# A change to a kernel

A Trainium2 kernel in raw Bass. Each change is traced through the code before it is run; then its result is given, and at the end why.

## The inputs

From the reference program:

~~~python
D_MODEL = 2048
BATCH = 1
SEQ = 256
DEPTH = 1
D_MIX = D_MODEL
D_POOL = D_MIX // 4
D_HYENA = 3 * D_MIX // 8
D_GMLP = D_MIX - D_POOL - D_HYENA
POOL_WINDOWS = (2, 4, 8, 16)
N_POOL_GROUPS = len(POOL_WINDOWS)
POOL_GROUP_DIM = D_POOL // N_POOL_GROUPS
HYENA_GROUP_DIM = 128
N_HYENA_GROUPS = D_HYENA // HYENA_GROUP_DIM
FILTER_BANDS = 16
FILTER_EMB = 1 + 2 * FILTER_BANDS
FILTER_HIDDEN = 64
DECAY_TARGET = 1e-2
FAST_DECAY_PCT = 0.3
SLOW_DECAY_PCT = 1.5
CHUNK = 128
GMLP_HEAD_DIM = 128
N_GMLP_HEADS = D_GMLP // GMLP_HEAD_DIM
D_IN_PROJ = D_POOL + 3 * D_HYENA + 2 * D_GMLP
D_FF = 5632
CONV_WIDTH = 3
RMS_EPS = 1e-6
LN_EPS = 1e-5
CHUNK_2 = 64
N_MEM = 256
NORM_EPS = 1e-6
NEG_INF = -1e30
A_HEADS = 8
A_HEAD_DIM = 128
A_WIDTH = A_HEADS * A_HEAD_DIM
A_LEFT_CHUNKS = 8
A_BAND = (A_LEFT_CHUNKS + 1) * CHUNK_2
REL_CLIP = 128
B_HEADS = 16
B_HEAD_DIM = 64
B_WIDTH = B_HEADS * B_HEAD_DIM
DECAY_LORA = 64
ICLR_LORA = 64
GN_EPS = 64e-5
C_HEADS = 4
C_HEAD_DIM = 256
def setup_inputs(seed=0):
    out = dict(first_inputs(seed))
    for name, value in second_inputs(seed + 1).items():
        if name != "x":
            out[name + "_2"] = value
    return out
def setup_inputs(seed=0):
    import zlib
    import numpy as np
    out = dict(_drawn_inputs(seed))
    spreads = {}
    factors = {'pool_b': 5.084,
     'hy_short_b': 6.621,
     'hy_filt_freq1': 8.0,
     'hy_filt_freq2': 8.0,
     'gm_ln_g': 2.891,
     'gm_ln_b': 7.042,
     'ffn_conv_b': 4.235,
     'a_q_g_2': 8.0,
     'a_k_g_2': 8.0,
     'b_mu_w_2': 64.0,
     'b_k_k_2': 64.0,
     'b_k_a_2': 12.271,
     'b_ln_b_2': 22.113,
     'mem_norm_g_2': 8.0,
     'c_q_g_2': 8.0,
     'c_k_g_2': 8.0,
     'a_rel_bias_2': 8.0,
     'b_w2_2': 5.691,
     'b_ln_w_2': 4.678}
    for name, (base, spread) in spreads.items():
        noise = np.random.default_rng([zlib.crc32(name.encode()), seed]).standard_normal(out[name].shape)
        drawn = base * np.exp(spread * noise) if base else spread * noise
        out[name] = jnp.asarray(drawn.astype(out[name].dtype))
    for name, factor in factors.items():
        out[name] = (out[name] * factor).astype(out[name].dtype)
    return out
~~~

## The kernel

This version passes the check below. Parts that the changes do not touch are left out, as marked.

~~~python
from contextlib import ExitStack, contextmanager
from itertools import count
import numpy as np
import concourse.bass as bass
from concourse import mybir
ALU = mybir.AluOpType
ACT = mybir.ActivationFunctionType
F32 = mybir.dt.float32
F32R = mybir.dt.float32r
AX_X = mybir.AxisListType.X
P = 128
T = 256
D = 2048
KT = D // P
HY = 6
D_HY = HY * P
FF_TILES = 5632 // P
FF_HALF = FF_TILES // 2
CHUNK = 64
NCH = T // CHUNK
HEADS_A = 8
HEADS_C = 4
SUB = 8
NEG = -1e30
TWO_PI = 2.0 * np.pi
ROUND = float(1.5 * 2 ** 23)
PI_HI = 6.28125
PI_LO = float(np.float32(TWO_PI - PI_HI))
PI_CUT = 3.1415925
RING = 4
UK = 4
UN = 256
U_IN = 17 * 4
U_OUT = 8 * 4
U_UP = FF_HALF * 4
U_DOWN = 4 * 11
U_LORA = 4
U_RA = HEADS_A * 16
U_MEM = 8 * 4
U_C = HEADS_C * 8
U_MERGE = 8 * 18
UNITS = U_IN + U_OUT + 2 * (U_UP + U_DOWN) + U_LORA + U_RA + U_MEM + U_C + U_MERGE + U_OUT
PARAMS = [("norm_mix", 16), ("pool_b", 4), ("pool_scale", 4), ("hy_w", 54), ("hy_b", 18), ("hy_skip", 6),
# ... lines 44 to 46 left out
COL = {}
# ... lines 48 to 51 left out
NPAR = _at
MU_R, MU_K, MU_V, K_K, K_A, R_K, LN_W, LN_B, RW_COLS = 0, 1, 2, 3, 4, 5, 6, 7, 10
CONSTS = [("ident", 128), ("upper", 64), ("upper_in", 64), ("lower_in", 64), ("lower_out", 64), ("ident64", 64),
          ("upper_eq", 64), ("ones", 128), ("head_ones", 128), ("center", 128), ("eps6", 1), ("eps5", 1),
          ("eps_gn", 1), ("eps12", 1)]
CC = {}
# ... lines 58 to 61 left out
NCONST = _at
# ... lines 63 to 87 left out
    tt = np.linspace(0.0, 1.0, T, dtype=f32)[:, None]
# ... lines 89 to 102 left out
MEM_QUARTERS = ((0, 1), (2, 3), (), ())
MEM_SPLIT = ((), (), (0, 1), (2, 3))
class Counts:
    def __init__(self, eng):
        self.eng = eng
        self.base = {}
        self.extra = {}
    def next(self, key, by=1):
        self.extra[key] = self.extra.get(key, 0) + by
        return self.now(key)
    def now(self, key):
        return self.base.get(key, 0) + self.extra.get(key, 0)
    @contextmanager
# ... lines 116 to 118 left out
        before = {k: base.get(k, 0) + extra.get(k, 0) for k in keys}
# ... lines 120 to 128 left out
def build(nc, a):
    out_ap = a["out"]
    with ExitStack() as ctx:
        def sb(name, shape, dt=F32):
            return ctx.enter_context(nc.sbuf_tensor(name, shape, dt))
        def sem(name):
            return ctx.enter_context(nc.semaphore(name))
        banks = [ctx.enter_context(nc.psum_tensor(f"bank{i}", [P, 512], F32)) for i in range(8)]
# ... lines 137 to 147 left out
        placed = {}
        def place(name, shape, at, dt=F32):
            size = 4 * int(np.prod(shape[1:]))
            assert at + size <= usable, (name, at + size, usable)
            placed[name] = at + size
            return nc.alloc_sbuf_tensor_at(name, shape, dt, offset=arena_at + at)
        K = 1024
        spare = place("spare", [P, 8], 105 * K)
        y_hi = place("y_hi", [P, KT, T], 0, F32R)
        y_lo = place("y_lo", [P, KT, T], 16 * K, F32R)
        scratch = place("scratch", [P, KT, T], 0)
        root = place("root", [P, T], 103 * K)
        acc = place("acc", [P, 4, T], 99 * K)
        x0 = place("x0", [P, HY, T], 32 * K)
        z1 = place("z1", [P, HY, T], 38 * K)
        zv = place("zv", [P, HY, T], 44 * K)
        k_re = place("k_re", [P, 2, D_HY], 50 * K)
        k_im = place("k_im", [P, 2, D_HY], 56 * K)
        dft = place("dft", [P, 4, 2, T], 62 * K)
        decay = place("decay", [P, 2, D_HY], 70 * K)
        f_fwd = place("f_fwd", [P, 2, D_HY], 76 * K)
        f_bwd = place("f_bwd", [P, 2, D_HY], 82 * K)
        f_sum = place("f_sum", [P, 2, D_HY], 88 * K)
        feat = place("feat", [33, T], 94 * K)
        fw1 = place("fw1", [33, 64], 95 * K)
        fw2 = place("fw2", [64, 64], 95 * K + 256)
        fh = [place(f"fh{i}", [64, T], (96 + i) * K) for i in range(4)]
        fw3 = place("fw3", [64, 2 * D_HY], 16 * K)
        gv = place("gv", [P, HY, T], 70 * K)
        gu = place("gu", [P, HY, T], 76 * K)
        gsq = place("gsq", [P, HY, T], 82 * K)
        gvt = place("gvt", [P, 2, D_HY], 82 * K)
        zt = place("zt", [P, 2, D_HY], 88 * K)
        ws = place("ws", [P, HY, P], 94 * K)
        pw = place("pw", [P, 4, P], 97 * K)
        bs = place("bs", [P, HY, P], 99 * K)
        prod = [place(f"prod{i}", [P, 384], (38 + 6) * K + 1536 * i) for i in range(4)]
        mix = place("mix", [P, 2, T], 44 * K)
        PW = 272
# ... lines 187 to 213 left out
        BK = place("m_BK", [P, 2, NCH, CHUNK], at)
# ... lines 215 to 227 left out
        S = place("S", [P, 2, CHUNK], at)
        SA = place("SA", [P, 2, CHUNK], 19 * K)
# ... lines 230 to 271 left out
        bank_read = [sem(f"bank_read{i}") for i in range(4)]
        psum_for_dve = sem("psum_for_dve")
        psum_for_act = sem("psum_for_act")
        dve_for_pe = sem("dve_for_pe")
        act_for_pe = sem("act_for_pe")
        dve_for_act = sem("dve_for_act")
        act_for_dve = sem("act_for_dve")
        dve_step = sem("dve_step")
# ... lines 280 to 286 left out
        lora_in = sem("lora_in")
        even_kept = sem("even_kept")
        free_early = sem("free_early")
        free_inv = sem("free_inv")
        free_lora = sem("free_lora")
        free_mem = sem("free_mem")
        keys_ready = sem("keys_ready")
        head_sums = sem("head_sums")
        sums_read = sem("sums_read")
        qk_squared = sem("qk_squared")
        qk_sums = sem("qk_sums")
        bias_in = sem("bias_in")
        bias_used = sem("bias_used")
        hidden_ready = sem("hidden_ready")
        head_written = sem("head_written")
        merged_ready = sem("merged_ready")
        stored = sem("stored")
        FILTER_BANKS = (((3, 4), (5, 6)), ((7, 2), (3, 4)))
        PROJ = [banks[0], banks[1], banks[3], banks[4]]
        def p2(b):
            return PROJ[b][:, :].rearrange("p (s t) -> p s t", s=2)
        def col(name, i=0):
            return par[:, bass.ds(COL[name] + i, 1)]
        def con_(name):
            s, n = CC[name]
            return con[:, s:s + n]
        def by_parity(ap2d):
            return ap2d.rearrange("p (t e) -> p e t", e=2)
        def b4(bank):
            return banks[bank][:, :].rearrange("p (c t) -> p c t", c=4)
        HALVES = (slice(0, 64), slice(64, P))
        STATE = (4, 2)
        OUT = (3, 5)
        def b64(bank):
            return banks[bank][:, 0:NCH * CHUNK].rearrange("p (c t) -> p c t", c=NCH)
        def bcast(ap2d, n):
            return ap2d.unsqueeze(1).broadcast_to([P, n, ap2d.shape[1]])
# ... lines 324 to 326 left out
        def _(pool):
# ... lines 328 to 345 left out
            for c in range(4):
                cs = slice(4 * c, 4 * c + 4)
                pool.dma_start(memx[:, cs, :], a["memT"][:, cs, :]).then_inc(mem_in[c], 16)
        @block.tensor
        def _(pe):
            n = Counts(pe)
            slots = count()
            def mm(out, lhsT, rhs, start=True, stop=True):
                return pe.matmul(out, lhsT, rhs, start=start, stop=stop, skip_group_check=True)
# ... lines 355 to 367 left out
            def group(bank, hi, lo, k0=0, units=4, tiles=2, filled=True, arriving=False, ready=None, then=None):
                if filled:
                    pe.wait_ge(bank_read[bank], n.now(("fill", bank)))
                n.next(("fill", bank))
                for u in range(units):
                    if arriving:
                        from_dve()
                    if ready:
                        pe.wait_ge(ready[0], ready[1][u])
                    unit(bank, k0 + UK * u, hi, lo, u == 0, u == units - 1, tiles)
                    if then and then[0] == u:
                        then[1]()
            def from_dve(k=1):
                pe.wait_ge(dve_for_pe, n.next("dve", k))
            def from_act(k=1):
                pe.wait_ge(act_for_pe, n.next("act", k))
            def norm_sums(*accs, k=2):
                from_dve()
                for i, src in enumerate(accs):
                    for t in range(k):
                        m = mm(banks[2][:, i * T:(i + 1) * T], con_("ones"), src[:, t, :], t == 0, t == k - 1)
                m.then_inc(psum_for_act, 1)
# ... lines 390 to 392 left out
            pe.wait_ge(filt_in, 3 * 16)
            mm(banks[3][0:64, 0:T], fw1[:, :], feat[:, :]).then_inc(psum_for_dve, 1)
            group(1, h_hi, h_lo, filled=False)
            from_act()
            mm(banks[3][0:64, 0:T], fw2[:, :], fh[3][:, :]).then_inc(psum_for_dve, 1)
            group(0, h_hi, h_lo)
            from_act()
            pe.wait_ge(tables_in, 3 * 16)
            for c in range(2):
                for q in range(4):
                    if c == 1:
                        from_dve()
                    mm(banks[3 + q][:, 0:384], by_parity(fh[3][:, :])[:, c, :], fw3[:, q * 384:(q + 1) * 384])\
                        .then_inc(psum_for_dve, 1)
            group(1, h_hi, h_lo)
            from_dve(4)
            from_dve()
            for tab, src in ((0, f_sum), (1, f_bwd)):
                for odd in range(2):
                    for c in range(2):
                        if tab and odd:
                            pe.wait_ge(even_kept, c + 1)
                        mm(banks[FILTER_BANKS[tab][odd][c]][:, 0:384], dft[:, tab, odd, 0:P],
                           src[:, odd, c * 384:(c + 1) * 384]).then_inc(psum_for_dve if odd else psum_for_act, 1)
            for p in range(4, 9):
                group(p % 2, h_hi, h_lo)
            group(1, h_hi, h_lo)
            from_dve()
            for c in range(2):
                for half in range(2):
                    b = 3 + 2 * c + half
                    for j in range(3):
                        m = pe.transpose(banks[b][:, j * P:(j + 1) * P], by_parity(z1[:, 3 * half + j, :])[:, c, :],
                                         con_("ident"))
                    m.then_inc(psum_for_act, 1)
            group(0, h_hi, h_lo)
            group(1, h_hi, h_lo)
            from_act(4)
            for i, (f, c) in enumerate(((0, 0), (0, 1), (1, 0), (1, 1))):
                if i >= 2:
                    from_dve()
                for part in range(2):
                    b = 3 + 2 * (i % 2) + part
                    for k in range(2):
                        m = mm(banks[b][:, 0:384], dft[:, part, k, f * P:(f + 1) * P],
                               zt[:, k, c * 384:(c + 1) * 384], k == 0, k == 1)
                m.then_inc(psum_for_dve, 1)
            group(0, h_hi, h_lo)
            from_dve(3)
            for j in range(HY):
                for odd in range(2):
                    o = banks[3 + j // 2][:, (j % 2) * T + odd * P:(j % 2) * T + (odd + 1) * P]
                    mm(o, k_re[:, odd, j * P:(j + 1) * P], dft[:, 2, 0, odd * P:(odd + 1) * P], True, False)
                    m = mm(o, k_im[:, odd, j * P:(j + 1) * P], dft[:, 3, 0, odd * P:(odd + 1) * P], False, True)
                if j % 2:
                    m.then_inc(psum_for_dve, 1)
            from_act()
            for j in range(HY):
                m = mm(banks[6][:, 0:T], con_("ones"), gv[:, j, :], j == 0, j == HY - 1)
            m.then_inc(psum_for_dve, 1)
            group(1, h_hi, h_lo)
            from_act()
            for j in range(HY):
                m = mm(banks[7][:, 0:T], con_("ones"), gsq[:, j, :], j == 0, j == HY - 1)
            m.then_inc(psum_for_act, 1)
            group(0, h_hi, h_lo)
            from_dve()
            for e in range(HY):
                for c in range(2):
                    i = 2 * c + e % 2
                    m = pe.transpose(banks[3 + e // 2][:, i * P:(i + 1) * P], gv[:, e, c * P:(c + 1) * P],
                                     con_("ident"))
                if e % 2:
                    m.then_inc(psum_for_act, 1)
            group(1, h_hi, h_lo)
            pe.wait_ge(mixer_in, 3 * 16)
            from_act(3)
            for e in range(HY):
# ... lines 471 to 473 left out
                if e % 2:
                    m.then_inc(psum_for_dve, 1)
            from_dve()
            for g in range(4):
                m = mm(banks[6 + g // 2][:, (g % 2) * T:(g % 2 + 1) * T], pw[:, g, :], pool_d[:, g, :])
            m.then_inc(psum_for_dve, 1)
            group(0, h_hi, h_lo)
            most, rest = n.next("dve"), n.next("dve")
# ... lines 482 to 486 left out
            def mean_square():
                pe.wait_ge(dve_for_pe, tiles_in[7])
                for t in range(2):
                    m = mm(banks[2][:, 0:T], con_("ones"), acc_x[:, t, :], t == 0, t == 1)
                m.then_inc(psum_for_act, 1)
            for half in range(2):
# ... lines 493 to 497 left out
                for q in range(4):
                    pair = (1, 0) if q % 2 else (2, 3)
                    for b in pair:
                        if half or q or b != 3:
                            pe.wait_ge(bank_read[b], n.now(("fill", b)))
                        n.next(("fill", b))
                    for u in range(11):
# ... lines 505 to 522 left out
            def product(out, lhs, rhs):
                return lambda hs, c: mm(out[hs, c, :], lhs(hs, c), rhs(hs, c))
            def of(t):
                return lambda hs, c: t[hs, c, :]
            def eye(hs, c):
                return con_("ident64")[hs, :]
            def corners(*products):
                n_, last = len(products), [None] * len(products)
                for j in range(n_):
                    turns = [(j, 0), ((j + 1) % n_, 1)]
                    for c in range(NCH):
                        for i, h in (turns if j == 0 else turns[::-1]):
                            last[i] = products[i](HALVES[h], c)
                return last
            part_slot = []
            def part(k, half=None, hi=h_hi, lo=h_lo, banks_of=(0, 1, 0, 1)):
                bank = banks_of[k // 4]
                if half != 1:
                    if k % 4 == 0:
                        pe.wait_ge(bank_read[bank], n.now(("fill", bank)))
                        n.next(("fill", bank))
                    pe.wait_ge(split_done, n.next("split"))
# ... lines 545 to 557 left out
            def heads(k, half=None):
                part(k, half)
                if k == 9 and half != 0:
                    pe.wait_ge(keys_ready, n.next("keys"))
                    mm(banks[7][:, 0:T], con_("head_ones"), small["sq"][:, :])
                    mm(banks[7][:, T:2 * T], con_("head_ones"), small["rk"][:, :]).then_inc(head_sums, 1)
                if k == 12:
                    pe.wait_ge(sums_read, n.next("sums"))
                    pe.wait_ge(qk_squared, n.next("qk"))
                    mm(banks[7][:, :], con_("ones"), qr[:, :, :].rearrange("p s t -> p (s t)")).then_inc(qk_sums, 1)
            def late(units):
                units(0)
# ... lines 570 to 574 left out
                p, q = corners(product(b4(3), m["b"], both), product(b4(5), m["k"], both))
                p.then_inc(psum_for_dve, 1)
                q.then_inc(psum_for_dve, 1)
                p, q = corners(product(b64(4), a_, m["b"]), product(b64(2), v_, eye))
                p.then_inc(psum_for_dve, 1)
                q.then_inc(psum_for_act, 1)
                from_act()
# ... lines 582 to 597 left out
                p, q = corners(product(b64(3), m["b1"], m["Q"]), product(b64(4), m["b2"], m["b1"]))
                p.then_inc(psum_for_dve, 1)
                q.then_inc(psum_for_act, 1)
                from_dve()
                mm(banks[7][:, 0:P], qk[:, 0, 0:P], qk[:, 1, 0:P])
                mm(banks[7][:, P:P + T], qk[:, 0, P:T], qk[:, 1, :]).then_inc(psum_for_dve, 1)
                units(2)
                from_act(3)
                from_dve()
                from_act()
                p, q = corners(product(b64(3), m["b3"], m["Q"]), product(b64(5), m["k"], eye))
                p.then_inc(psum_for_dve, 1)
                q.then_inc(psum_for_act, 1)
                units(3)
# ... lines 612 to 655 left out
                def sa_of(c):
                    return SA[:, c % 2, :] if c else bd["b1"][:, 0, :]
                def state(c):
                    for h in range(2):
                        hs = HALVES[h]
                        mm(banks[STATE[h]][hs, 0:CHUNK], bd["Bt"][hs, c, :], sa_of(c)[hs, :], True, False)
                    for h in range(2):
                        hs = HALVES[h]
                        t = mm(banks[STATE[h]][hs, 0:CHUNK], bd["Kk"][hs, c, :], bd["Vt"][hs, c, :], False, True)
                    t.then_inc(psum_for_dve, 1)
# ... lines 666 to 678 left out
                def solve(c):
                    from_dve()
                    for h in range(2):
                        hs = HALVES[h]
                        t = mm(banks[STATE[h]][hs, 0:CHUNK], bd["b2"][hs, c, :], S[hs, c % 2, :])
                    t.then_inc(psum_for_dve, 1)
# ... lines 685 to 731 left out
            def channel_sums(src, bank=7):
                for s in range(2):
                    m = mm(banks[bank][:, 0:T], con_("ones"), src[:, s, :], s == 0, s == 1)
                m.then_inc(psum_for_act, 1)
# ... lines 736 to 755 left out
            for j in range(4):
# ... lines 757 to 773 left out
                for q in range(2):
                    for s in range(2):
                        m = mm(banks[3][:, q * T:(q + 1) * T], cqs[:, 2 * j + s, q * P:(q + 1) * P],
                               mk[:, 2 * j + s, :], s == 0, s == 1)
                m.then_inc(psum_for_dve, 1)
                if j:
                    part(4 * j + 2, None, mh_hi, mh_lo)
# ... lines 781 to 787 left out
            from_act(2)
            pe.wait_ge(bank_read[1], n.now(("fill", 1)))
            for c in range(2):
                for s in range(2):
# ... lines 792 to 795 left out
            for h in range(HEADS_C):
                o = banks[(3, 4, 5, 7)[h]]
                for s in range(2):
                    for c in range(2):
                        m = mm(o[:, s * T:(s + 1) * T], mvt[:, c, (2 * h + s) * P:(2 * h + s + 1) * P],
                               cpt[h][:, c, :], c == 0, c == 1)
                m.then_inc(psum_for_dve, 1)
            y_split = n.next("dve")
            for j in range(8):
# ... lines 805 to 813 left out
        def _(sp):
            for c in range(4):
                cs = slice(4 * c, 4 * c + 4)
                sp.dma_start(x[:, cs, :], a["xT"][:, cs, :]).then_inc(x_in[c], 16)
            sp.dma_start(par[:, :], a["par"]).then_inc(tab_in, 16)
            sp.dma_start(con[:, :], a["con"]).then_inc(tab_in, 16)
# ... lines 820 to 827 left out
            for j in range(8):
                sp.wait_ge(bank_read[j % 2], final_fill[j % 2] + j // 2 + 1)
                sp.dma_start(out_ap[:, 2 * j:2 * j + 2, :], obuf[:, 2 * j:2 * j + 2, :]).then_inc(stored, 16)
            sp.wait_ge(stored, 16 * 8)
        @block.scalar
        def _(act):
            n = Counts(act)
            slots = count()
            def send(ins, to):
                ins.then_inc(to, 1)
            def copy(out, in_, scale=1.0):
                return act.activation(out, in_, ACT.Copy, scale=scale)
            def split():
                slot = next(slots) % RING
                u = n.next("unit")
                act.wait_ge(landed[slot], n.next(("landed", slot), 16))
                if not isinstance(u, int) or u > RING:
                    act.wait_ge(unit_used, u - RING)
                copy(w_hi[slot][:, :, :], raw[slot][:, :, :]).then_inc(hi_done, 1)
            def split4(k=4):
                for _ in range(k):
                    split()
            def group_done():
                act.wait_ge(unit_used, n.now("unit") - RING)
            def psum(k=1):
                act.wait_ge(psum_for_act, n.next("psum", k))
            def from_dve(k=1):
                act.wait_ge(dve_for_act, n.next("dve", k))
            def to_pe(ins):
                ins.then_inc(act_for_pe, 1)
            def to_dve(ins):
                ins.then_inc(act_for_dve, 1)
            def squares(src, sq, arrived):
                for c in range(4):
                    act.wait_ge(arrived[c], 16)
                    cs = slice(4 * c, 4 * c + 4)
                    to_dve(act.activation(sq[:, cs, :], src[:, cs, :], ACT.Square))
            def root_of_mean(dst, src):
                psum()
                to_dve(act.activation(dst, src, ACT.Sqrt, bias=con_("eps6"), scale=1.0 / D))
            def high_halves(f, hi, with_units=False, quarters=range(4)):
                for c in quarters:
                    if with_units:
                        split()
                    cs = slice(4 * c, 4 * c + 4)
                    from_dve()
                    to_dve(copy(hi[:, cs, :], f[:, cs, :]))
# ... lines 875 to 879 left out
            def hyena(p):
                dst = (x0, z1, zv)[p // 3]
                j = 2 * (p % 3)
                b = p % 2
                group_done()
                n.next(("fill", b))
                for s in range(2):
                    m = act.activation(dst[:, j + s, :], p2(b)[:, s, :], ACT.Identity,
                                       bias=col("hy_b", 2 * p + s), scale=col("hy_w", 18 + 2 * p + s))
                to_dve(m)
            def sine():
                from_dve()
                to_pe(act.activation(fh[3][:, :], fh[2][:, :], ACT.Sin))
# ... lines 893 to 902 left out
            for tab, dst in enumerate((k_re, k_im)):
                for c in range(2):
                    psum()
                    copy(dst[:, 0, c * 384:(c + 1) * 384], banks[FILTER_BANKS[tab][0][c]][:, 0:384])\
                        .then_inc(even_kept, 1)
            for p in range(4, 9):
                split4()
                hyena(p)
            def gelu(p):
                dst = gv if p < 12 else gu
                j = 2 * (9, 10, 11, 12, 15, 16).index(p) % 6
                group_done()
                n.next(("fill", p % 2))
                act.activation(dst[:, j:j + 2, :], p2(p % 2), ACT.Gelu_apprx_tanh).then_inc(bank_read[p % 2], 1)
            def y_half(tile, k, s):
                from_dve()
                to_dve(copy(y_hi[:, tile:tile + k, :], y_part[:, s:s + k, :]))
            split4()
            gelu(9)
            for c in range(2):
                for half in range(2):
                    psum()
                    to_pe(copy(zt[:, c, half * 384:(half + 1) * 384], banks[3 + 2 * c + half][:, 0:384]))
            split4()
            gelu(10)
            split4()
            group_done()
            n.next(("fill", 1))
            act.activation(gv[:, 4:6, :], p2(1), ACT.Gelu_apprx_tanh).then_inc(bank_read[1], 1)
            split4()
            gelu(12)
            act.wait_ge(bank_read[0], n.now(("fill", 0)))
            act.activation(root[:, 0:1], gv[:, 5, 0:1], ACT.Copy).then_inc(act_for_pe, 1)
            for k in range(3):
                y_half(4 + 2 * k, 2, 2 * (k % 2))
            from_dve()
            to_pe(act.activation(gsq[:, :, :], gv[:, :, :], ACT.Square))
            def pool_in(p, b):
                group_done()
                n.next(("fill", b))
                copy(pool_x[:, 2 * (p - 13):2 * (p - 13) + 2, 8:8 + T], p2(b)).then_inc(bank_read[b], 1)
            split4()
            pool_in(13, 1)
            psum()
            to_dve(act.activation(root[:, :], banks[7][:, 0:T], ACT.Sqrt, bias=con_("eps5"), scale=1.0 / D_HY))
            split4()
            pool_in(14, 0)
            for k in range(3):
                psum()
                to_pe(copy(gvt[:, :, 2 * k * P:(2 * k + 2) * P],
                           banks[3 + k][:, :].rearrange("p (c t) -> p c t", c=2)))
# ... lines 954 to 961 left out
            def high_pair(tile):
                from_dve()
                pair = bass.ds(tile, 2)
                to_dve(copy(h_hi[:, pair, :], scratch2[:, pair, :]))
# ... lines 966 to 973 left out
            def land(k):
                return {("landed", s): 16 * k // RING for s in range(RING)}
            def centre_tap(half, tile, q, b):
                n.next(("fill", b))
                act.wait_ge(bank_read[b], n.now(("fill", b)))
                base = half * (8 * FF_HALF) + tile * 8
                for s in range(2):
                    m = act.activation(conv_o[:, q, s, :], scaled_up[:, q, s, :], ACT.Identity,
                                       bias=col("ffn", base + (4 * s + 3)), scale=col("ffn", base + (4 * s + 1)))
                to_dve(m)
            def silu(q):
                from_dve()
                to_dve(act.activation(conv_o[:, q, 0, :], conv_o[:, q, 0, :], ACT.Silu))
            def hidden_high(tile, q):
                from_dve()
                to_dve(copy(m_hi[:, tile, :], conv_m[:, q, :]))
            def split_and_finish(half, tile, q, b):
                split()
                centre_tap(half, tile, q, b)
                split()
                silu(q)
                split()
                hidden_high(tile, q)
# ... lines 997 to 1016 left out
            n.next(("fill", 1))
            copy(lx[:, 1:257], p2(1)[:, 0, :]).then_inc(bank_read[1], 1)
            from_dve()
            to_pe(act.activation(lt[0:64, :], lt[0:64, :], ACT.Tanh))
            def flat(t):
                return t[:, :, :].rearrange("p c t -> p (c t)")
            def keep(name, bank):
                psum()
                to_pe(copy(flat(bd[name]), banks[bank][:, 0:NCH * CHUNK]))
            ep4 = small["ep"][:, :].rearrange("p (c t) -> p c t", c=NCH)
            def heads(k, g):
# ... lines 1028 to 1031 left out
                if k == 3:
                    copy(small["pr"][:, 1:257], p2(0)[:, 0, :])
                    copy(small["pk"][:, 1:257], p2(0)[:, 1, :]).then_inc(bank_read[0], 1)
                if k == 7:
                    act.wait_ge(keys_ready, n.next("keys"))
# ... lines 1037 to 1041 left out
                if k == 11:
                    act.activation(qr[:, :, :], p2(0), ACT.Square).then_inc(qk_squared, 1)
                    copy(qk[:, :, :], p2(0)).then_inc(bank_read[0], 1)
                if k == 12:
                    act.wait_ge(qk_sums, n.next("qk"))
# ... lines 1047 to 1055 left out
            def queries(k):
                split()
                if k % 4 == 3:
                    h, b = k // 4, (k // 4) % 2
                    group_done()
                    n.next(("fill", b))
                    copy(cqs[:, 2 * h:2 * h + 2, :], p2(b)).then_inc(bank_read[b], 1)
            def late(units):
                keep("Vt", 2)
# ... lines 1065 to 1125 left out
            def query_squares(h):
                act.wait_ge(bank_read[h % 2], n.now(("fill", h % 2)))
                to_pe(act.activation(csq[:, :, :], cqs[:, 2 * h:2 * h + 2, :], ACT.Square))
# ... lines 1129 to 1149 left out
            def key_root():
                psum()
                to_dve(act.activation(mroot[:, :], banks[7][:, 0:T], ACT.Sqrt, bias=con_("eps6"),
                                      scale=1.0 / (2 * P)))
# ... lines 1154 to 1204 left out
        def _(dve):
            n = Counts(dve)
            slots = count()
            def split():
                slot = next(slots) % RING
                dve.wait_ge(hi_done, n.next("unit"))
                dve.tensor_tensor(w_lo[slot][:, :, :], raw[slot][:, :, :], w_hi[slot][:, :, :].bitcast(F32),
                                  ALU.subtract).then_inc(split_done, 1)
            def split4(k=4):
                for _ in range(k):
                    split()
            def group_done():
                dve.wait_ge(unit_used, n.now("unit") - RING)
            def psum(k=1):
                dve.wait_ge(psum_for_dve, n.next("psum", k))
            def from_act(k=1):
                dve.wait_ge(act_for_dve, n.next("act", k))
            def step(ins):
                ins.then_inc(dve_step, 1)
                n.next("step")
            def settle():
                dve.wait_ge(dve_step, n.now("step"))
            def to_pe(ins):
                ins.then_inc(dve_for_pe, 1)
                n.next("to_pe")
            def settle_pe():
                dve.wait_ge(dve_for_pe, n.now("to_pe"))
            def to_act(ins):
                ins.then_inc(dve_for_act, 1)
                n.next("to_act")
            def settle_act():
                dve.wait_ge(dve_for_act, n.now("to_act"))
            def read(ins, b):
                ins.then_inc(bank_read[b], 1)
            def own_bank(b):
                dve.wait_ge(bank_read[b], n.now(("fill", b)))
            def tt(out, x_, y_, op):
                return dve.tensor_tensor(out, x_, y_, op)
            def stt(out, x_, s, y_, op0, op1):
                return dve.scalar_tensor_tensor(out, x_, s, y_, op0, op1)
            def ts(out, x_, s0, s1=None, op0=ALU.mult, op1=None):
                return dve.tensor_scalar(out, x_, s0, s1, op0) if op1 is None else \
                    dve.tensor_scalar(out, x_, s0, s1, op0, op1)
            def low(lo, f, hi):
                return tt(lo, f, hi.bitcast(F32), ALU.subtract)
            def sum_quarter(c, sq, dst):
                from_act()
                if c == 1:
                    step(tt(dst[:, :, :], sq[:, 0:4, :], sq[:, 4:8, :], ALU.add))
                elif c:
                    step(tt(dst[:, :, :], dst[:, :, :], sq[:, 4 * c:4 * c + 4, :], ALU.add))
                settle()
                if c == 3:
                    to_pe(tt(dst[:, 0:2, :], dst[:, 0:2, :], dst[:, 2:4, :], ALU.add))
            def normalised(src, gain, f, hi, lo, rt, with_units=False, quarters=range(4)):
                def scaled(c):
                    for t in range(4 * c, 4 * c + 4):
                        m = stt(f[:, t, :], src[:, t, :], gain(t), rt[:, :], ALU.mult, ALU.mult)
                    to_act(m)
# ... lines 1264 to 1272 left out
            def inverted(rt):
                from_act()
                step(dve.reciprocal(rt[:, :], rt[:, :]))
                settle()
# ... lines 1277 to 1297 left out
            def taps(dst, b, w0, w2):
                o = p2(b)
                for s in range(2):
                    step(stt(dst[s][:, 1:T], o[:, s, 0:T - 1], w0[s], dst[s][:, 1:T], ALU.mult, ALU.add))
                settle()
                return [lambda s=s: stt(dst[s][:, 0:T - 1], o[:, s, 1:T], w2[s], dst[s][:, 0:T - 1], ALU.mult,
                                        ALU.add) for s in range(2)]
            def hyena(p):
                dst = (x0, z1, zv)[p // 3]
                j = 2 * (p % 3)
                b = p % 2
                from_act()
                n.next(("fill", b))
                last = taps([dst[:, j + s, :] for s in range(2)], b, [col("hy_w", 2 * p + s) for s in range(2)],
                            [col("hy_w", 36 + 2 * p + s) for s in range(2)])
                step(last[0]())
                read(last[1](), b)
# ... lines 1315 to 1351 left out
            for tab, dst in enumerate((k_re, k_im)):
                for c in range(2):
                    dve.wait_ge(even_kept, 2 * tab + c + 1)
                    psum()
                    cs = slice(c * 384, (c + 1) * 384)
                    even, odd = dst[:, 0, cs], banks[FILTER_BANKS[tab][1][c]][:, 0:384]
                    step(tt(dst[:, 1, cs], *((odd, even) if tab else (even, odd)), ALU.subtract))
                    step(tt(even, even, odd, ALU.add))
            for p in range(4, 9):
                split4()
                hyena(p)
            own_bank(0)
            own_bank(1)
            settle()
            to_pe(tt(z1[:, :, :], z1[:, :, :], zv[:, :, :], ALU.mult))
            for p in (9, 10, 11):
                split4()
                n.next(("fill", p % 2))
            for i, (f, c) in enumerate(((0, 0), (0, 1), (1, 0), (1, 1))):
                psum()
                zr, zi = (banks[3 + 2 * (i % 2) + k][:, 0:384] for k in range(2))
                cs = slice(c * 384, (c + 1) * 384)
                kr, ki = k_re[:, f, cs], k_im[:, f, cs]
                if i == 0:
                    settle_pe()
                step(tt(prod[0][:, :], zr, kr, ALU.mult))
                step(tt(prod[1][:, :], zi, ki, ALU.mult))
                step(tt(prod[2][:, :], zr, ki, ALU.mult))
                to_pe(tt(prod[3][:, :], zi, kr, ALU.mult))
                settle()
                settle_pe()
                if f == 0:
                    step(tt(kr, prod[0][:, :], prod[1][:, :], ALU.subtract))
                    step(tt(ki, prod[2][:, :], prod[3][:, :], ALU.add))
                else:
                    re1, im1 = prod[0][:, :], prod[2][:, :]
                    re0, im0 = k_re[:, 0, cs], k_im[:, 0, cs]
                    step(tt(re1, re1, prod[1][:, :], ALU.subtract))
                    step(tt(im1, im1, prod[3][:, :], ALU.add))
                    settle()
                    step(tt(kr, re0, re1, ALU.subtract))
                    step(tt(ki, im0, im1, ALU.add))
                    step(tt(re0, re0, re1, ALU.add))
                    (to_pe if i == 3 else step)(tt(im0, im0, im1, ALU.subtract))
                settle()
            settle_pe()
            split4()
            n.next(("fill", 0))
            def y_low(tile, k, s, last=None):
                from_act()
                m = low(y_lo[:, tile:tile + k, :], y_part[:, s:s + k, :], y_hi[:, tile:tile + k, :])
                (to_pe if last else step)(m)
            for k in range(3):
                psum()
                for s in range(2):
                    step(stt(mix[:, s, :].rearrange("p (t e) -> p t e", e=2),
                             z1[:, 2 * k + s, :].rearrange("p (t e) -> p t e", e=2), col("hy_skip", 2 * k + s),
                             banks[3 + k][:, s * T:(s + 1) * T].rearrange("p (e t) -> p t e", e=2),
                             ALU.mult, ALU.add))
                settle()
                s = 2 * (k % 2)
                to_act(tt(y_part[:, s:s + 2, :], mix[:, :, :], x0[:, 2 * k:2 * k + 2, :], ALU.mult))
                settle_act()
                y_low(4 + 2 * k, 2, s)
                settle()
            dve.memset(pool_x[:, :, 0:8], 0.0)
            dve.memset(pool_x[:, :, 8 + T:PW], 0.0).then_inc(free_inv, 1)
            psum()
            for j in range(HY):
                m = stt(gv[:, j, :], banks[6][:, 0:T], -1.0 / D_HY, gv[:, j, :], ALU.mult, ALU.add)
            to_act(m)
            settle_act()
            split4()
            n.next(("fill", 1))
            from_act()
            step(dve.reciprocal(root[:, :], root[:, :]))
            settle()
            step(tt(gv[:, :, :], gv[:, :, :], bcast(root[:, :], HY), ALU.mult))
            settle()
            for j in range(HY):
                m = ts(gv[:, j, :], gv[:, j, :], col("gm_g", j), col("gm_b", j), ALU.mult, ALU.add)
            to_pe(m)
            split4()
            n.next(("fill", 0))
            own_bank(1)
            own_bank(0)
# ... lines 1438 to 1454 left out
            def gated(k, last=None):
                s = 2 * (k % 2)
                for i in range(2):
                    step(tt(y_part[:, s + i, :].rearrange("p (c q) -> p c q", c=2),
                            banks[3 + k][:, i * T:(i + 1) * T].rearrange("p (c q) -> p c q", c=2),
                            bcast(bs[:, 2 * k + i, :], 2), ALU.add))
                settle()
                to_act(tt(y_part[:, s:s + 2, :], y_part[:, s:s + 2, :], gu[:, 2 * k:2 * k + 2, :], ALU.mult))
                settle_act()
                y_low(10 + 2 * k, 2, s, last)
                settle()
# ... lines 1466 to 1482 left out
            def residual(tile, b, out=None):
                group_done()
                n.next(("fill", b))
                t = x[:, bass.ds(tile, 2), :]
                dst = t if out is None else out[:, bass.ds(tile, 2), :]
                read(tt(dst, t, p2(b), ALU.add), b)
# ... lines 1489 to 1493 left out
            def gained_pair(tile, gain):
                for s in range(2):
                    one = bass.ds(tile + s, 1)
                    m = ts(scratch2[:, one, :], x[:, one, :], gain(tile + s))
                to_act(m)
            def low_pair(tile):
                from_act()
                pair = bass.ds(tile, 2)
                to_pe(low(h_lo[:, pair, :], scratch2[:, pair, :], h_hi[:, pair, :]))
# ... lines 1503 to 1513 left out
            def scale_rows(q, b):
                group_done()
                n.next(("fill", b))
                read(tt(scaled_up[:, q, :, :], p2(b), bcast(root2[:, :], 2), ALU.mult), b)
            def side_taps(half, tile, q):
                base = half * (8 * FF_HALF) + tile * 8
                o, u = conv_o[:, q, :, :], scaled_up[:, q, :, :]
                from_act()
                for s in range(2):
                    step(stt(o[:, s, 1:T], u[:, s, 0:T - 1], col("ffn", base + 4 * s), o[:, s, 1:T], ALU.mult, ALU.add))
                settle()
                to_act(stt(o[:, 0, 0:T - 1], u[:, 0, 1:T], col("ffn", base + 2), o[:, 0, 0:T - 1], ALU.mult, ALU.add))
                step(stt(o[:, 1, 0:T - 1], u[:, 1, 1:T], col("ffn", base + 6), o[:, 1, 0:T - 1], ALU.mult, ALU.add))
            def gate_hidden(q):
                from_act()
                settle()
                to_act(tt(conv_m[:, q, :], conv_o[:, q, 0, :], conv_o[:, q, 1, :], ALU.mult))
            def hidden_low(tile, q):
                from_act()
                settle_act()
                low(m_lo[:, tile, :], conv_m[:, q, :], m_hi[:, tile, :]).then_inc(hidden_ready, 1)
            def split_and_finish(half, tile, q):
                split()
                side_taps(half, tile, q)
                split()
                gate_hidden(q)
                split()
                hidden_low(tile, q)
# ... lines 1542 to 1588 left out
            def residual_normed(ts_):
                for t in ts_:
                    step(stt(x[:, t, :], x[:, t, :], col("norm_final", t), root2[:, :], ALU.mult, ALU.mult))
            a4, b4_ = (t[:, :, :].rearrange("p g (c t) -> p (g c) t", t=CHUNK) for t in (cum, ping))
            def prefix(k):
                src, dst = ((a4, b4_), (b4_, a4))[k % 2]
                s = 1 << k
                step(tt(dst[:, :, s:CHUNK], src[:, :, s:CHUNK], src[:, :, 0:CHUNK - s], ALU.add))
                step(dve.tensor_copy(dst[:, :, 0:s], src[:, :, 0:s]))
                settle()
            def c4(t):
                return t.rearrange("p (c t) -> p c t", c=NCH)
            def flat(t):
                return t[:, :, :].rearrange("p c t -> p (c t)")
# ... lines 1603 to 1661 left out
            def queries(k):
                split()
                if k == 9:
                    dve.memset(stat[:, 9:10], 0.0).then_inc(free_mem, 1)
                if k % 4 == 3:
                    n.next(("fill", (k // 4) % 2))
            def y_tile(i):
                return yall[:, bass.ds(i, 1), :].rearrange("p o t -> p (o t)")
# ... lines 1670 to 1727 left out
                def decay_of(c, hs=slice(0, P)):
                    return ep4[hs, c, CHUNK:CHUNK + 1]
                def solved(c):
                    if c < NCH - 1:
                        step(ts(S_dec[:, :], S[:, c % 2, :], decay_of(c)))
                    psum()
                    for h, send in ((0, step), (1, to_pe)):
                        hs = HALVES[h]
                        send(tt(SA[hs, c % 2, :], banks[STATE[h]][hs, 0:CHUNK], bd["b1"][hs, c, :], ALU.add))
                    settle()
                def state(c):
                    psum()
                    for h, send in ((0, step), (1, to_pe)):
                        hs = HALVES[h]
                        send(stt(S[hs, (c + 1) % 2, :], banks[STATE[h]][hs, 0:CHUNK], decay_of(c, hs), S_dec[hs, :],
                                 ALU.mult, ALU.add))
                    settle_pe()
# ... lines 1745 to 1815 left out
            def keys(j):
                from_act()
                step(dve.reciprocal(mroot[:, :], mroot[:, :]))
                settle()
                for s in range(2):
                    m = stt(mk[:, 2 * j + s, :], cpair[:, s, :], col("ck_g", s), mroot[:, :], ALU.mult, ALU.mult)
                    (step, to_act)[s](m)
# ... lines 1823 to 1891 left out
SHAPES = {"units": (UNITS, P, UK * UN), "xT": (P, KT, T), "memT": (P, KT, T), "par": (P, NPAR),
# ... lines 1893 to 1895 left out
def lay_out(v):
    def tiles(vec):
        return np.ascontiguousarray(vec.reshape(-1, P).T)
    def units(w, cols):
        w = w[:, cols].reshape(-1, UK, P, len(cols) // UN, UN)
        return w.transpose(3, 0, 2, 1, 4).reshape(-1, P, UK * UN)
    def cols_of(tile_list):
        return np.concatenate([np.arange(t * P, (t + 1) * P) for t in tile_list])
    def down(w, half):
        w = w[half * FF_HALF * P:(half + 1) * FF_HALF * P].reshape(11, 2, P, 4, 512)
        return w.transpose(3, 0, 2, 1, 4).reshape(-1, P, UK * UN)
# ... lines 1907 to 1914 left out
    AQ, AK, AV, AZ, BR, BK_, BV, BZ = (8 * i for i in range(8))
# ... lines 1916 to 1920 left out
    CQ, GA = 65, 81
# ... lines 1922 to 1932 left out
    def put(name, cols, at=0):
        par[:cols.shape[0], COL[name] + at:COL[name] + at + cols.shape[1]] = cols
# ... lines 1935 to 1963 left out
    dft, feat, decay, inv = hyena_tables()
# ... lines 1965 to 1979 left out
def kernel(**inputs):
# ... lines 1981 to 1985 left out
    for name, shape in SHAPES.items():
        assert arrays[name].shape == shape, (name, arrays[name].shape, shape)
        aps[name] = nc.dram_tensor(f"in_{name}", shape, F32, kind="ExternalInput").ap()
    aps["out"] = nc.dram_tensor("out_y", (P, KT, T), F32, kind="ExternalOutput").ap()
# ... lines 1990 to 1994 left out
~~~

## The check

Each version is built for the chip and then run in the instruction-level simulator with its race detector on. The run must end, and the outputs must be finite and agree with the reference within bounds. A version can fail by a data race, a semaphore race, a deadlock, NaN or inf, wrong values, a read of memory that it has not written, or a refusal by the build. The simulator fills memory that was never written with NaN and refuses most reads of bytes that still belong to an earlier tile.

## Change 1, to the kernel above

~~~diff
--- before.py
+++ after.py
@@ -163,6 +163,8 @@
         zv = place("zv", [P, HY, T], 44 * K)
         k_re = place("k_re", [P, 2, D_HY], 50 * K)
         k_im = place("k_im", [P, 2, D_HY], 56 * K)
+        z_re = place("z_re", [P, 2, D_HY], 0)
+        z_im = place("z_im", [P, 2, D_HY], 6 * K)
         dft = place("dft", [P, 4, 2, T], 62 * K)
         decay = place("decay", [P, 2, D_HY], 70 * K)
         f_fwd = place("f_fwd", [P, 2, D_HY], 76 * K)
@@ -302,6 +304,7 @@
         merged_ready = sem("merged_ready")
         stored = sem("stored")
         FILTER_BANKS = (((3, 4), (5, 6)), ((7, 2), (3, 4)))
+        SIGNAL_BANKS = (((3, 4), (5, 6)), ((7, 2), (3, 4)))
         PROJ = [banks[0], banks[1], banks[3], banks[4]]
         def p2(b):
             return PROJ[b][:, :].rearrange("p (s t) -> p s t", s=2)
@@ -428,17 +431,21 @@
             group(0, h_hi, h_lo)
             group(1, h_hi, h_lo)
             from_act(4)
-            for i, (f, c) in enumerate(((0, 0), (0, 1), (1, 0), (1, 1))):
-                if i >= 2:
-                    from_dve()
+            for c in range(2):
                 for part in range(2):
-                    b = 3 + 2 * (i % 2) + part
-                    for k in range(2):
-                        m = mm(banks[b][:, 0:384], dft[:, part, k, f * P:(f + 1) * P],
-                               zt[:, k, c * 384:(c + 1) * 384], k == 0, k == 1)
-                m.then_inc(psum_for_dve, 1)
+                    if c and part:
+                        pe.wait_ge(even_kept, 4 + 1)
+                        from_dve()
+                    for odd in range(2):
+                        mm(banks[SIGNAL_BANKS[c][part][odd]][:, 0:384], dft[:, part, odd, 0:P],
+                           zt[:, odd, c * 384:(c + 1) * 384]).then_inc(psum_for_dve if odd else psum_for_act, 1)
             group(0, h_hi, h_lo)
-            from_dve(3)
+            from_act()
+            from_dve()
+            for j in range(HY):
+                m = mm(banks[6][:, 0:T], con_("ones"), gv[:, j, :], j == 0, j == HY - 1)
+            m.then_inc(psum_for_dve, 1)
+            from_dve()
             for j in range(HY):
                 for odd in range(2):
                     o = banks[3 + j // 2][:, (j % 2) * T + odd * P:(j % 2) * T + (odd + 1) * P]
@@ -446,10 +453,6 @@
                     m = mm(o, k_im[:, odd, j * P:(j + 1) * P], dft[:, 3, 0, odd * P:(odd + 1) * P], False, True)
                 if j % 2:
                     m.then_inc(psum_for_dve, 1)
-            from_act()
-            for j in range(HY):
-                m = mm(banks[6][:, 0:T], con_("ones"), gv[:, j, :], j == 0, j == HY - 1)
-            m.then_inc(psum_for_dve, 1)
             group(1, h_hi, h_lo)
             from_act()
             for j in range(HY):
@@ -929,10 +932,15 @@
             group_done()
             n.next(("fill", 1))
             act.activation(gv[:, 4:6, :], p2(1), ACT.Gelu_apprx_tanh).then_inc(bank_read[1], 1)
+            act.wait_ge(bank_read[1], n.now(("fill", 1)))
+            act.activation(root[:, 0:1], gv[:, 5, 0:1], ACT.Copy).then_inc(act_for_pe, 1)
+            for c in range(2):
+                for part, dst in enumerate((z_re, z_im)):
+                    psum()
+                    copy(dst[:, 0, c * 384:(c + 1) * 384], banks[SIGNAL_BANKS[c][part][0]][:, 0:384])\
+                        .then_inc(even_kept, 1)
             split4()
             gelu(12)
-            act.wait_ge(bank_read[0], n.now(("fill", 0)))
-            act.activation(root[:, 0:1], gv[:, 5, 0:1], ACT.Copy).then_inc(act_for_pe, 1)
             for k in range(3):
                 y_half(4 + 2 * k, 2, 2 * (k % 2))
             from_dve()
@@ -1367,32 +1375,31 @@
             for p in (9, 10, 11):
                 split4()
                 n.next(("fill", p % 2))
-            for i, (f, c) in enumerate(((0, 0), (0, 1), (1, 0), (1, 1))):
-                psum()
-                zr, zi = (banks[3 + 2 * (i % 2) + k][:, 0:384] for k in range(2))
+            for c in range(2):
                 cs = slice(c * 384, (c + 1) * 384)
-                kr, ki = k_re[:, f, cs], k_im[:, f, cs]
-                if i == 0:
-                    settle_pe()
-                step(tt(prod[0][:, :], zr, kr, ALU.mult))
-                step(tt(prod[1][:, :], zi, ki, ALU.mult))
-                step(tt(prod[2][:, :], zr, ki, ALU.mult))
-                to_pe(tt(prod[3][:, :], zi, kr, ALU.mult))
+                for part, dst in enumerate((z_re, z_im)):
+                    dve.wait_ge(even_kept, 4 + 2 * c + part + 1)
+                    psum()
+                    even, odd = dst[:, 0, cs], banks[SIGNAL_BANKS[c][part][1]][:, 0:384]
+                    step(tt(dst[:, 1, cs], *((odd, even) if part else (even, odd)), ALU.subtract))
+                    (step if c else to_pe)(tt(even, even, odd, ALU.add))
                 settle()
                 settle_pe()
-                if f == 0:
-                    step(tt(kr, prod[0][:, :], prod[1][:, :], ALU.subtract))
-                    step(tt(ki, prod[2][:, :], prod[3][:, :], ALU.add))
-                else:
-                    re1, im1 = prod[0][:, :], prod[2][:, :]
-                    re0, im0 = k_re[:, 0, cs], k_im[:, 0, cs]
-                    step(tt(re1, re1, prod[1][:, :], ALU.subtract))
-                    step(tt(im1, im1, prod[3][:, :], ALU.add))
+                for f in range(2):
+                    kr, ki = k_re[:, f, cs], k_im[:, f, cs]
+                    zr, zi = z_re[:, f, cs], z_im[:, f, cs]
+                    for p_, (x_, y_) in zip(prod, ((zr, kr), (zi, ki), (zr, ki), (zi, kr))):
+                        step(tt(p_[:, :], x_, y_, ALU.mult))
                     settle()
-                    step(tt(kr, re0, re1, ALU.subtract))
-                    step(tt(ki, im0, im1, ALU.add))
-                    step(tt(re0, re0, re1, ALU.add))
-                    (to_pe if i == 3 else step)(tt(im0, im0, im1, ALU.subtract))
+                    re1, im1 = (prod[0][:, :], prod[2][:, :]) if f else (kr, ki)
+                    step(tt(re1, prod[0][:, :], prod[1][:, :], ALU.subtract))
+                    step(tt(im1, prod[2][:, :], prod[3][:, :], ALU.add))
+                    settle()
+                re0, im0 = k_re[:, 0, cs], k_im[:, 0, cs]
+                step(tt(kr, re0, re1, ALU.subtract))
+                step(tt(ki, im0, im1, ALU.add))
+                step(tt(re0, re0, re1, ALU.add))
+                (to_pe if c else step)(tt(im0, im0, im1, ALU.subtract))
                 settle()
             settle_pe()
             split4()
@@ -1401,6 +1408,7 @@
                 from_act()
                 m = low(y_lo[:, tile:tile + k, :], y_part[:, s:s + k, :], y_hi[:, tile:tile + k, :])
                 (to_pe if last else step)(m)
+            psum()
             for k in range(3):
                 psum()
                 for s in range(2):
@@ -1416,7 +1424,6 @@
                 settle()
             dve.memset(pool_x[:, :, 0:8], 0.0)
             dve.memset(pool_x[:, :, 8 + T:PW], 0.0).then_inc(free_inv, 1)
-            psum()
             for j in range(HY):
                 m = stt(gv[:, j, :], banks[6][:, 0:T], -1.0 / D_HY, gv[:, j, :], ALU.mult, ALU.add)
             to_act(m)
~~~

### Trace

1. The hunks in order:
   - Placement: `z_re` at bytes 0 to 6K and `z_im` at 6K to 12K of the arena, both `[P, 2, 768]` fp32.
   - `SIGNAL_BANKS`: (3,4), (5,6), (7,2), (3,4).
   - PE: four two-step accumulations become eight single matmuls. The waits around them change, and the `ones` sum of `gv` into bank 6 moves before the inverse.
   - ACT: the `root[:, 0:1]` copy moves before `gelu(12)`. Four even-half copies are added, each incrementing `even_kept`.
   - DVE: it combines halves into `z_re`/`z_im`, then forms the products. The bank 6 `psum()` moves before the three inverse ones.

2. Who owns arena bytes 0 to 12K? `y_hi` and `scratch` both start at 0. Each `y_hi` tile is 1K, so `z_re` lies on tiles 0-5 and `z_im` on tiles 6-11. The early `scratch` contents feed `h_hi`/`h_lo`, which the PE has consumed in projection groups long before. The ACT copy waits on `psum_for_act` from a PE already past them. The first visible `y_hi` writer afterwards is `y_half(4 + 2*k, ...)`, tiles 4 to 9. It waits on `to_act(tt(y_part...))`, issued after DVE's `settle()` and `settle_pe()` on every product read. The WAR is closed by `dve_for_act`. `fw3` starts at 16K and does not overlap. Some placements are left out, so nothing is claimed about them.

3. Is every byte of `z_re`/`z_im` written before it is read? ACT writes `dst[:, 0, c*384:(c+1)*384]` for both c and both parts. DVE writes `dst[:, 1, cs]`, then row 0 in place. DVE waits `even_kept` first. The products follow `settle()` and `settle_pe()`, which cover both the `step` and the `to_pe` results. All bytes have a writer.

4. `even_kept` values. The filter leaves 4. The ACT order is (c0,p0)=5, (c0,p1)=6, (c1,p0)=7, (c1,p1)=8. The DVE waits are `4 + 2*c + part + 1` = 5, 6, 7, 8. The PE waits 5. All increments come from ACT, in one order.

5. `dve_for_pe`, relative count. The DVE sends 1 at c0/p0, 2 at c0/p1 and 3 at the last `im0` of c=1; for c=1 the combining adds use `step`. The PE takes 1 at c=1/part=1, 1 before the bank 6 sum and 1 before the inverse. Total 3 against 3. The removed code was 1+1+3 against 4+1, so both balance and later waits keep their offsets.

6. `psum_for_dve`: the PE sends 4 for the odd halves, then 1 for bank 6, then 3 for the inverse. The DVE takes 4, then the moved `psum()`, then 3 in the k loop. The order matches, and the old `psum()` before the `gv` update is gone. `psum_for_act`: 4 transposes, then 4 even halves, then the `gsq` sum. ACT takes 4 for `zt`, 4 in the new loop, then the one before the Sqrt. `act_for_pe`: 4 for `zt`, then the root copy, then `gsq`; the PE takes 4, 1, 1. All agree.

7. Bank reuse.
   - Banks 3-6 held the z1 transposes, read by ACT; `from_act(4)` closes that.
   - Banks 7 and 2 last held filter halves. DVE waited for that even copy and settled before `to_pe(tt(z1...))`, which the PE took before the transposes.
   - At c=1/part=1, banks 3 and 4 are rewritten. ACT's read of 3 is `even_kept` 5. DVE's two reads of 4 finish by the first `to_pe`, which is the second of the two.

8. Bank 6 takes the `ones` sum. Its last reader is DVE at c0/p1, whose final read is the second `to_pe`. The PE's second `from_dve()` stands before that matmul. Bank 6 must then hold until the DVE `gv` update. The inverse writes banks 3, 4, 5 through `3 + j // 2`; the `gsq` sum writes 7; the transposes write 3-5. Bank 6 is next written by the pool matmuls, after a later `from_dve()`. The value survives.

9. Does the inverse write banks 3-5 too soon? The PE's third `from_dve()` is the final `im0`. By then DVE has waited `even_kept` 8, which covers ACT's reads of 3 (c1/p1) and 5 (c0/p1), and has itself read bank 4. Bank 7 for `gsq` was read by ACT at c1/p0, before ACT's `gsq` Square, whose increment the PE awaits. No bank has two engines on it at once.

10. Is `gv` complete at the moved root copy? The index formula gives `gelu(9)` tiles 0-1, `gelu(10)` tiles 2-3 and p=11 tiles 4-5; `gelu(12)` goes to `gu`. ACT waits `bank_read[1]` at its fill count, which p=11 has just raised. The Trainium skill's page "PSUM — Partial Sum Buffer" states that ScalarE queues are strict FIFO, and tiles 0-3 come from earlier ACT instructions than the p=11 one. The DVE overwrite of `gv` still follows the bank 6 increment, now taken earlier.

11. Could the engines block each other? At the signal stage the PE has finished groups 9, 10, 11. ACT has split the units of group 12, since `group_done` trails by RING, so its path to even copy 5 needs only group 11 used and its own `bank_read[1]`. DVE has done `split4` for p=9, 10, 11, which provides group 12's low halves. The PE at c1/p1 waits for ACT copy 5 and DVE's first add; both need only c0/p0, already issued. PE group 12 needs `bank_read[0]` from `gelu(10)`. The third `from_dve()` needs c=1 on DVE, fed by matmuls already issued. DVE's next `split4` needs ACT's split of group 13, which needs group 12 used, and the PE issues that group before this wait. No cycle.

12. Are the halves the right arithmetic? `zt[:, c, ...]` holds parity c, from `by_parity(z1...)`. The filter uses the same table slices `dft[:, tab, odd, 0:P]` and forms row 1 as even-odd for cosine and odd-even for sine. With a mirrored second half, angle' = pi - angle, so cosine gains (-1)^t and sine gains -(-1)^t, the signs used. `hyena_tables` is partly left out. Yet the passing code multiplied filter spectra built by this fold with direct transforms from the same table, so their row 1 must share one order.

13. Complex product. f=0 puts zr*kr - zi*ki in `kr` and zr*ki + zi*kr in `ki`. f=1 puts the same in `prod[0]` and `prod[2]`. After the loop `kr`, `ki` name row 1. Then row 1 = re0-re1 and im0+im1, row 0 = re0+re1 and im0-im1, as before. `settle()` stands between products, combinations, the next f and the next c, so `prod` is never overwritten while a read is pending.

14. `prod` shares bytes with `zv` at 44K. The removed `settle_pe()` at i=0 guarded the z1*zv read. The new `settle_pe()` before the first product counts that same increment, so the guard remains.

15. Legality: each combining `tt` has one PSUM input and one SBUF input, and the products have none from PSUM. Matmul outputs are 384 fp32 columns, within a bank. All operands start at partition 0.

16. Weighing: no step left a fault. The riskiest access is the PE's rewrite of banks 3 and 4 at c=1/part=1, closed by `pe.wait_ge(even_kept, 4 + 1)` and `from_dve()`. Next is `z_re` lying under `y_hi` tiles 4 and 5, closed by `dve_for_act`. The remaining doubt is the unseen table and unseen placements. The forecast is a pass.

Verdict before the run: it passes the check (chance of passing: 88 in 100).

### Result

The version passed the check. It also gave the right result on a Trainium2 chip.

## Why change 1 passed

A near version failed with a data race:

~~~text
PsumBankConflict: PSUM bank conflict (core 0): PE WRITE(bank6) and the earlier DVE READ(bank6) both use PSUM bank 6, partitions 0-31, and nothing orders them: the earlier instruction is DVE instruction #149 and engine PE is only synchronized with DVE instructions through #147.
Prior Instruction I-19015 : DVE TensorTensor out=[dt.float32@z_im_61_set:[[1536, 128], [1, 384]]] in=[dt.float32@z_im_61_set:[[1536, 128], [1, 384]], dt.float32@bank6_set:[[512, 128], [1, 384]]] op=AluOpType.add  update:S[dve_step]++1
[cut]
~~~

From that version to this one:

~~~diff
--- before.py
+++ after.py
@@ -442,4 +442,5 @@
             group(0, h_hi, h_lo)
             from_act()
+            from_dve()
             for j in range(HY):
                 m = mm(banks[6][:, 0:T], con_("ones"), gv[:, j, :], j == 0, j == HY - 1)
@@ -1382,5 +1383,5 @@
                     even, odd = dst[:, 0, cs], banks[SIGNAL_BANKS[c][part][1]][:, 0:384]
                     step(tt(dst[:, 1, cs], *((odd, even) if part else (even, odd)), ALU.subtract))
-                    (to_pe if c == 0 and part == 0 else step)(tt(even, even, odd, ALU.add))
+                    (step if c else to_pe)(tt(even, even, odd, ALU.add))
                 settle()
                 settle_pe()
~~~

The easiest place to break is bank 6. `SIGNAL_BANKS` puts the odd half of c=0, part=1 there, and DVE reads it twice, last in `tt(even, even, odd, ALU.add)`. The change also moves the `ones` sum over `gv` into bank 6 ahead of the inverse, so PE rewrites the bank soon after that read.

Two lines hold the order. `(step if c else to_pe)(...)` makes both c=0 adds raise `dve_for_pe`. PE takes the first at c=1, part=1, before it rewrites banks 3 and 4, and the second in the `from_dve()` placed just before the sum.

Among the combining adds, the near version raised `dve_for_pe` only for `c == 0 and part == 0`, and it had no `from_dve()` before the sum. Its message fits: PE is synchronized through DVE #147, the part=0 add. #149 is the part=1 add, with `z_im` as output and `bank6` as input and an update on `dve_step`, which PE does not wait on here. The code's waits leave the pair unordered. The Trainium skill's page "PSUM — Partial Sum Buffer" says two engines must not access one bank and quadrant at once.

The counts stay even: DVE raises 2 and then 1 at the last `im0`; PE takes 1, 1 and 1.

The trace in hindsight. The forecast was right. Step 8 decided it, with the count in step 5. Step 1 is false in "four two-step accumulations": the removed loop had four trips with two parts each, so eight two-step accumulations, 16 matmuls. Step 10 rests `gv` tiles 2-3 on strict FIFO at ScalarE; the firmer closing is that PE's group 12 first waits for `bank_read[0]`, which `gelu(10)` raises, before the bank 6 sum. Step 12 rested on `hyena_tables`, partly left out, and step 2 on placements left out. The pass settles the fold's signs and row order as far as the check's bounds show, and that the left-out placements raised no fault in the run.

To carry over. When a matmul is moved earlier into a PSUM bank that another engine drains, find that engine's last read of the bank and check that this very instruction, or a later compute instruction or explicit drain of that engine, not an earlier one, raises a semaphore count that PE waits for before the write, directly or through a chain of waits.
